# # Reworked kernel tail: merging of the scattered expert rows, last down-projection scatter, final norm and output stores

A Trainium2 kernel in raw Bass, reviewed for correctness before it was run.

## The reference

~~~python
import jax
import jax.numpy as jnp
from jax import lax
import numpy as np
D_MODEL = 1024
BATCH = 1
SEQ = 256
DEPTH = 2
GRID_W = 64
N_MIXERS = 2
NORM_EPS = 1e-6
ROPE_THETA = 10000.0
RET_HEADS = 4
RET_DK = 256
RET_DV = 512
RET_QK = RET_HEADS * RET_DK
RET_V = RET_HEADS * RET_DV
RET_CHUNK = 128
ATT_HEADS = 8
ATT_KV_HEADS = 2
ATT_HD = 128
ATT_GROUP = ATT_HEADS // ATT_KV_HEADS
ATT_Q = ATT_HEADS * ATT_HD
ATT_KV = ATT_KV_HEADS * ATT_HD
Q_BLOCK = 128
D_FF = 2816
N_EXPERTS = 8
TOP_K = 2
D_FF_EXPERT = 3584
kernel_name = 'hybrid_retention_gqa_moe_adaln_encoder'
def rmsnorm(x, g):
    x32 = x.astype(jnp.float32)
    y = x32 * lax.rsqrt(jnp.mean(x32 * x32, axis=-1, keepdims=True) + NORM_EPS)
    return y.astype(x.dtype) * g
def modulate(h, shift, scale):
    return h * (1 + scale[:, None, :]) + shift[:, None, :]
def rope_1d(x, pos):
    d = x.shape[-1]
    freqs = ROPE_THETA ** (-jnp.arange(0, d // 2, dtype=jnp.float32) * 2.0 / d)
    ang = pos[:, None] * freqs[None, :]
    cos = jnp.cos(ang)[None, :, None, :].astype(x.dtype)
    sin = jnp.sin(ang)[None, :, None, :].astype(x.dtype)
    x1, x2 = jnp.split(x, 2, axis=-1)
    return jnp.concatenate([x1 * cos - x2 * sin, x1 * sin + x2 * cos], axis=-1)
def axial_rope(x, row, col):
    half = x.shape[-1] // 2
    return jnp.concatenate([rope_1d(x[..., :half], row), rope_1d(x[..., half:], col)], axis=-1)
def grid_positions(seq_len):
    rows = seq_len // GRID_W
    row = jnp.repeat(jnp.arange(rows, dtype=jnp.float32), GRID_W)
    col = jnp.tile(jnp.arange(GRID_W, dtype=jnp.float32), rows)
    return row, col
def chunk_retention(q, k, v, gamma, include_diag):
    bsz, seq, heads, dk = q.shape
    dv = v.shape[-1]
    n = seq // RET_CHUNK
    log_g = jnp.log(gamma)
    idx = jnp.arange(RET_CHUNK, dtype=jnp.float32)
    diff = idx[:, None] - idx[None, :]
    mask = diff >= 0 if include_diag else diff > 0
    d_intra = jnp.where(mask[None], jnp.exp(jnp.maximum(diff, 0.0)[None] * log_g[:, None, None]), 0.0).astype(q.dtype)
    xi = jnp.exp((idx[:, None] + 1.0) * log_g[None, :]).astype(q.dtype)
    zeta = jnp.exp((RET_CHUNK - 1.0 - idx[:, None]) * log_g[None, :]).astype(q.dtype)
    chunk_decay = jnp.exp(RET_CHUNK * log_g).astype(q.dtype)
    qc = q.reshape(bsz, n, RET_CHUNK, heads, dk)
    kc = k.reshape(bsz, n, RET_CHUNK, heads, dk)
    vc = v.reshape(bsz, n, RET_CHUNK, heads, dv)
    scores = jnp.einsum('bnihd,bnjhd->bnhij', qc, kc) * d_intra[None, None]
    y_intra = jnp.einsum('bnhij,bnjhe->bnihe', scores, vc)
    def step(state, inp):
        q_i, k_i, v_i = inp
        y_cross = jnp.einsum('bihd,bhde->bihe', q_i, state) * xi[None, :, :, None]
        state = state * chunk_decay[None, :, None, None] + jnp.einsum('bjhd,bjhe->bhde', k_i * zeta[None, :, :, None], v_i)
        return state, y_cross
    xs = (jnp.moveaxis(qc, 1, 0), jnp.moveaxis(kc, 1, 0), jnp.moveaxis(vc, 1, 0))
    state0 = jnp.zeros((bsz, heads, dk, dv), q.dtype)
    _, y_cross = lax.scan(step, state0, xs)
    y = y_intra + jnp.moveaxis(y_cross, 0, 1)
    return y.reshape(bsz, seq, heads, dv)
def retention_mixer(h, w_in, decay_logit, gn_g, w_out, row, col):
    bsz, seq, _ = h.shape
    proj = h @ w_in
    q, k, v, g = jnp.split(proj, [RET_QK, 2 * RET_QK, 2 * RET_QK + RET_V], axis=-1)
    q = axial_rope(q.reshape(bsz, seq, RET_HEADS, RET_DK), row, col)
    k = axial_rope(k.reshape(bsz, seq, RET_HEADS, RET_DK), row, col) * (RET_DK ** -0.5)
    v = v.reshape(bsz, seq, RET_HEADS, RET_DV)
    gamma = jax.nn.sigmoid(decay_logit.astype(jnp.float32))
    fwd = chunk_retention(q, k, v, gamma[0], True)
    bwd = jnp.flip(chunk_retention(jnp.flip(q, 1), jnp.flip(k, 1), jnp.flip(v, 1), gamma[1], False), 1)
    y = (fwd + bwd).astype(jnp.float32)
    mu = jnp.mean(y, axis=-1, keepdims=True)
    var = jnp.mean(jnp.square(y - mu), axis=-1, keepdims=True)
    y = ((y - mu) * lax.rsqrt(var + NORM_EPS)).reshape(bsz, seq, RET_V).astype(h.dtype) * gn_g
    return (jax.nn.silu(g) * y) @ w_out
def gqa_mixer(h, w_qkv, q_norm_g, k_norm_g, w_out, row, col):
    bsz, seq, _ = h.shape
    proj = h @ w_qkv
    q, k, v = jnp.split(proj, [ATT_Q, ATT_Q + ATT_KV], axis=-1)
    q = axial_rope(rmsnorm(q.reshape(bsz, seq, ATT_HEADS, ATT_HD), q_norm_g), row, col)
    k = axial_rope(rmsnorm(k.reshape(bsz, seq, ATT_KV_HEADS, ATT_HD), k_norm_g), row, col)
    v = v.reshape(bsz, seq, ATT_KV_HEADS, ATT_HD)
    nb = seq // Q_BLOCK
    qb = q.reshape(bsz, nb, Q_BLOCK, ATT_KV_HEADS, ATT_GROUP, ATT_HD).transpose(1, 0, 2, 3, 4, 5)
    scale = ATT_HD ** -0.5
    def block(q_blk):
        s = jnp.einsum('bqkgd,bskd->bkgqs', q_blk, k).astype(jnp.float32) * scale
        p = jax.nn.softmax(s, axis=-1).astype(v.dtype)
        return jnp.einsum('bkgqs,bskd->bqkgd', p, v)
    o = lax.map(block, qb)
    o = o.transpose(1, 0, 2, 3, 4, 5).reshape(bsz, seq, ATT_Q)
    return o @ w_out
def swiglu(h, w_gate, w_up, w_down):
    return (jax.nn.silu(h @ w_gate) * (h @ w_up)) @ w_down
def moe_swiglu(h, w_router, b_router, w_gate, w_up, w_down):
    logits = (h @ w_router).astype(jnp.float32) + b_router.astype(jnp.float32)
    top_v, top_i = lax.top_k(logits, TOP_K)
    top_w = jax.nn.softmax(top_v, axis=-1)
    combine = jnp.sum(jax.nn.one_hot(top_i, N_EXPERTS, dtype=jnp.float32) * top_w[..., None], axis=-2).astype(h.dtype)
    out = jnp.zeros_like(h)
    for e in range(N_EXPERTS):
        out = out + combine[..., e:e + 1] * swiglu(h, w_gate[e], w_up[e], w_down[e])
    return out
def setup_inputs(seed: int = 0) -> dict:
    key = jax.random.key(seed)
    ks = iter(jax.random.split(key, 40))
    D = D_MODEL
    def nrm(shape, scale):
        return jax.random.normal(next(ks), shape, jnp.float32) * scale
    def gain(n):
        return 1.0 + nrm((n,), 0.02)
    a = 5.0 + jnp.arange(RET_HEADS, dtype=jnp.float32)
    base_logit = jnp.log(2.0 ** a - 1.0)
    inp = {}
    inp['x'] = nrm((BATCH, SEQ, D), 1.0)
    inp['c'] = nrm((BATCH, D), 1.0)
    inp['l0_ada_w'] = nrm((D, 6 * D), 0.5 * D ** -0.5)
    inp['l0_ada_b'] = nrm((6 * D,), 0.01)
    inp['l0_norm1_g'] = gain(D)
    inp['l0_norm2_g'] = gain(D)
    inp['l0_ret_w_in'] = nrm((D, 2 * RET_QK + 2 * RET_V), D ** -0.5)
    inp['l0_ret_decay_logit'] = base_logit[None, :] + nrm((2, RET_HEADS), 0.01)
    inp['l0_ret_gn_g'] = gain(RET_V)
    inp['l0_ret_w_out'] = nrm((RET_V, D), RET_V ** -0.5)
    inp['l0_ffn_w_gate'] = nrm((D, D_FF), D ** -0.5)
    inp['l0_ffn_w_up'] = nrm((D, D_FF), D ** -0.5)
    inp['l0_ffn_w_down'] = nrm((D_FF, D), D_FF ** -0.5)
    inp['l1_ada_w'] = nrm((D, 6 * D), 0.5 * D ** -0.5)
    inp['l1_ada_b'] = nrm((6 * D,), 0.01)
    inp['l1_norm1_g'] = gain(D)
    inp['l1_norm2_g'] = gain(D)
    inp['l1_attn_w_qkv'] = nrm((D, ATT_Q + 2 * ATT_KV), D ** -0.5)
    inp['l1_attn_q_norm_g'] = gain(ATT_HD)
    inp['l1_attn_k_norm_g'] = gain(ATT_HD)
    inp['l1_attn_w_out'] = nrm((ATT_Q, D), ATT_Q ** -0.5)
    inp['l1_moe_w_router'] = nrm((D, N_EXPERTS), D ** -0.5)
    inp['l1_moe_b_router'] = nrm((N_EXPERTS,), 0.01)
    inp['l1_moe_w_gate'] = nrm((N_EXPERTS, D, D_FF_EXPERT), D ** -0.5)
    inp['l1_moe_w_up'] = nrm((N_EXPERTS, D, D_FF_EXPERT), D ** -0.5)
    inp['l1_moe_w_down'] = nrm((N_EXPERTS, D_FF_EXPERT, D), D_FF_EXPERT ** -0.5)
    inp['final_ada_w'] = nrm((D, 2 * D), 0.5 * D ** -0.5)
    inp['final_ada_b'] = nrm((2 * D,), 0.01)
    inp['final_norm_g'] = gain(D)
    return inp
def reference(x, c, l0_ada_w, l0_ada_b, l0_norm1_g, l0_norm2_g, l0_ret_w_in, l0_ret_decay_logit, l0_ret_gn_g, l0_ret_w_out, l0_ffn_w_gate, l0_ffn_w_up, l0_ffn_w_down, l1_ada_w, l1_ada_b, l1_norm1_g, l1_norm2_g, l1_attn_w_qkv, l1_attn_q_norm_g, l1_attn_k_norm_g, l1_attn_w_out, l1_moe_w_router, l1_moe_b_router, l1_moe_w_gate, l1_moe_w_up, l1_moe_w_down, final_ada_w, final_ada_b, final_norm_g):
    seq = x.shape[1]
    row, col = grid_positions(seq)
    c_act = jax.nn.silu(c)
    layers = [
        (l0_ada_w, l0_ada_b, l0_norm1_g, l0_norm2_g,
         (l0_ret_w_in, l0_ret_decay_logit, l0_ret_gn_g, l0_ret_w_out),
         (l0_ffn_w_gate, l0_ffn_w_up, l0_ffn_w_down)),
        (l1_ada_w, l1_ada_b, l1_norm1_g, l1_norm2_g,
         (l1_attn_w_qkv, l1_attn_q_norm_g, l1_attn_k_norm_g, l1_attn_w_out),
         (l1_moe_w_router, l1_moe_b_router, l1_moe_w_gate, l1_moe_w_up, l1_moe_w_down)),
    ]
    for i in range(DEPTH):
        ada_w, ada_b, n1, n2, mix_p, ffn_p = layers[i]
        mod = c_act @ ada_w + ada_b
        sh1, sc1, g1, sh2, sc2, g2 = jnp.split(mod, 6, axis=-1)
        h = modulate(rmsnorm(x, n1), sh1, sc1)
        if i % N_MIXERS == 0:
            m = retention_mixer(h, *mix_p, row, col)
        else:
            m = gqa_mixer(h, *mix_p, row, col)
        x = x + g1[:, None, :] * m
        h = modulate(rmsnorm(x, n2), sh2, sc2)
        if i % 2 == 0:
            f = swiglu(h, *ffn_p)
        else:
            f = moe_swiglu(h, *ffn_p)
        x = x + g2[:, None, :] * f
    fmod = c_act @ final_ada_w + final_ada_b
    fsh, fsc = jnp.split(fmod, 2, axis=-1)
    return modulate(rmsnorm(x, final_norm_g), fsh, fsc)
_drawn_inputs = setup_inputs
def setup_inputs(seed=0):
    import zlib
    import numpy as np
    out = dict(_drawn_inputs(seed))
    spreads = {}
    factors = {'l0_ada_b': 3.97,
     'l0_norm1_g': 5.802,
     'l0_norm2_g': 5.995,
     'l0_ret_gn_g': 6.686,
     'l1_ada_b': 4.733,
     'l1_norm1_g': 8.0,
     'l1_norm2_g': 18.632,
     'l1_attn_q_norm_g': 8.0,
     'l1_attn_k_norm_g': 8.0,
     'l1_moe_b_router': 29.209,
     'final_ada_b': 4.39,
     'final_norm_g': 7.756}
    for name, (base, spread) in spreads.items():
        noise = np.random.default_rng([zlib.crc32(name.encode()), seed]).standard_normal(out[name].shape)
        drawn = base * np.exp(spread * noise) if base else spread * noise
        out[name] = jnp.asarray(drawn.astype(out[name].dtype))
    for name, factor in factors.items():
        out[name] = (out[name] * factor).astype(out[name].dtype)
    return out
~~~

## The kernel before

This version passed the check below.

Parts that the change does not touch are left out, as marked.

~~~python
from contextlib import ExitStack
import numpy as np
import concourse.bass as bass
from concourse import mybir
P = 128
D = 1024
SEQ = 256
TT = SEQ // P
KT = D // P
GRID_W = 64
RH, RDK, RDV = 4, 256, 512
RQK, RV = RH * RDK, RH * RDV
W_IN = 2 * RQK + 2 * RV
AH, AKV, AHD = 8, 2, 128
QKV = (AH + 2 * AKV) * AHD
FF = 2816
E = 8
FE = 3584
EPS = 1e-6
ROPE_THETA = 10000.0
F32 = mybir.dt.float32
F32R = mybir.dt.float32r
I32 = mybir.dt.int32
U32 = mybir.dt.uint32
ALU = mybir.AluOpType
ACT = mybir.ActivationFunctionType
AX = mybir.AxisListType
UW = 2048
RING = 6
HRING = 3
CB = 512
U_RET = 0
N_IN = W_IN // CB
U_ROUT = U_RET + 2 * N_IN
FCH = 256
N_FF = FF // FCH
OUT_ORDER = ((0, 0), (0, 1), (0, 2), (1, 0), (1, 1), (1, 2), (0, 3), (1, 3))
U_FF = U_ROUT + 2 * (RV // CB)
U_QKV = U_FF + 3 * N_FF
QKV_ORDER = (2, 0, 1)
AQ_BANK = (7, 3, 2, 3, 2)
O_BANK = (7, 3, 7, 3, 7, 3, 7, 4)
QKV_BANK = ((0, 1), (2, 4), (0, 1))
U_AOUT = U_QKV + 2 * (QKV // CB)
U_MOE = U_AOUT + 2 * (D // CB)
ECH = 512
N_EC = FE // ECH
UNITS_ITEM = 6 * N_EC
U_END = U_MOE + E * UNITS_ITEM
SLOTS = 128
NOWHERE = 4096
N_TAB = 16
AC = 512
AK = KT // 2
A_IN = 8
A_FIN = A_IN
A_L1 = A_FIN + 4
A_FF = A_L1
A_AT = A_FF + N_FF - 1
A_END = A_AT + 2
HALF = D // 2
C_ID = 0
C_ONE = C_ID + P
C_EPS = C_ONE + P
C_TRI = C_EPS + 8
C_IOTA = C_TRI + P
C_RC = C_IOTA + P
C_RS = C_RC + TT * 2 * 64
C_AC = C_RS + TT * 2 * 64
C_AS = C_AC + TT * 2 * 32
C_N = C_AS + TT * 2 * 32
# ... lines 72 to 98 left out
def encoder(nc, x, l0_ada_w, l0_ada_b, l0_norm2_g, l0_ret_w_in, l0_ret_decay_logit,
# ... lines 100 to 104 left out
    with ctx:
# ... lines 106 to 114 left out
        def sem(name):
            return ctx.enter_context(nc.semaphore(name))
# ... lines 117 to 155 left out
        R = top[0]
        KW = 256
# ... lines 158 to 239 left out
        bank = ctx.enter_context(nc.psum_tensor("bank", [P, 8, 512], F32))
        fin_dram = nc.dram_tensor("fin_rows", [1, 2 * D], F32, kind="Internal").ap()
        h_dram = nc.dram_tensor("h_rows", [SEQ, D], F32, kind="Internal").ap()
        y_dram = nc.dram_tensor("y_rows", [2 * SEQ, D], F32, kind="Internal").ap()
# ... lines 244 to 395 left out
        def pre_sum(half):
            return hs[:, :, half * HALF:(half + 1) * HALF]
        def rows(w):
            return w.rearrange("(k p) n -> p k n", p=P)
        def bcast(v, n):
            return v.partition_broadcast(P)
        w_in_v, w_out_v = rows(l0_ret_w_in), rows(l0_ret_w_out)
        fg_v, fu_v, fd_v = rows(l0_ffn_w_gate), rows(l0_ffn_w_up), rows(l0_ffn_w_down)
        qkv_v, ao_v = rows(l1_attn_w_qkv), rows(l1_attn_w_out)
        mg_v = l1_moe_w_gate.rearrange("e (k p) n -> e p k n", p=P)
        mu_v = l1_moe_w_up.rearrange("e (k p) n -> e p k n", p=P)
        md_v = l1_moe_w_down.rearrange("e (k p) n -> e p k n", p=P)
        COL_BANK = (4, 3)
        def hi_e(b):
            i = (b - U_MOE) % 6
            return hi[:, (i + 1) % HRING, :] if i < HRING else (hi_m, hi_h, hi_r)[i - HRING][:, :]
        def hi_o(k):
            return (hi_h[:, :], hi_n[:, :], hi[:, 2, :], hi[:, 0, :])[k]
        block = ctx.enter_context(nc.Block())
        @block.sync
        def _(sp):
            sp.sem_inc(w_used, RING)
            for i in range(2):
                sp.sem_inc(a_free[i], 1)
            sp.sem_inc(a_sum, 2)
# ... lines 421 to 435 left out
            def load_pair(b, k0, cols, more=0):
                sp.wait_ge(w_used, b + more + 1)
                dst_ap = stage[:, b % RING, :].rearrange("p (k g n) -> p k g n", k=4, g=2)
                for g, wv in enumerate((fg_v, fu_v)):
                    sp.dma_start(dst_ap[:, :, g, :], wv[:, k0:k0 + 4, cols]).then_inc(w_load[b % RING], 16)
            def load_ada(c, half, w, bias, col, more=0):
                sp.wait_ge(a_free[half], c + 1 + more)
                sp.dma_start(ada_w[:, half], rows(w)[:, AK * half:AK * half + AK, bass.ds(col, AC)]).then_inc(a_load[half], 16)
                if half == 0:
                    sp.dma_start(ada_b[0:1, :], bias.unsqueeze(0)[:, bass.ds(col, AC)]).then_inc(a_load[half], 16)
            def load_pre(half, k):
                src = rows(l0_ada_w)[:, k, 0:2 * D].rearrange("p (s n) -> p s n", s=2)
# ... lines 448 to 453 left out
            for t in range(TT):
                sp.dma_start(xs[:, t, :], xv[:, t, :]).then_inc(x_in[t], 16)
            load_pre(0, 0)
            sp.dma_start(cst[:, 0:C_TRI], consts[:, 0:C_TRI]).then_inc(const_in, 16)
            for k in range(1, KT):
                load_pre(0, k)
            first = stage[:, 0, :].rearrange("p (k n) -> p k n", k=4)
            sp.dma_start(first[:, 0:2, :], w_in_v[:, 0:2, 0:CB]).then_inc(w_first, 16)
            sp.sem_inc(w_load[0], 16)
            sp.dma_start(first[:, 2:4, :], w_in_v[:, 2:4, 0:CB]).then_inc(w_load[0], 16)
            load_in(1)
            for u, ks in ((2, range(0, 2)), (3, range(2, 8))):
# ... lines 466 to 541 left out
            load_ada(A_AT + 1, 1, l1_ada_w, l1_ada_b, (A_AT + 1 - A_L1) * AC)
            chunks(0, 0, 5, N_EC)
            sp.wait_ge(r_meta, 1)
            passes = sp.value_load(meta[0:1, 2 * N_TAB:2 * N_TAB + 1], min_val=E, max_val=E + 3)
            with sp.Fori(1, passes) as w:
                e = sp.value_load(meta[0:1, bass.ds(w, 1)], min_val=0, max_val=E - 1)
                before = sp.value_load(meta[0:1, bass.ds(w - 1, 1)], min_val=0, max_val=E - 1)
                load_gate_up(e, U_MOE - 2, slice(0, ECH), w * UNITS_ITEM)
                load_down(before, U_MOE + 2, 4 * (N_EC - 1), w * UNITS_ITEM)
                chunks(e, w * UNITS_ITEM, 1, N_EC)
            last = sp.value_load(meta[0:1, bass.ds(passes - 1, 1)], min_val=0, max_val=E - 1)
            load_down(last, U_MOE - 2, 4 * (N_EC - 1), passes * UNITS_ITEM)
            sp.wait_ge(stored, 32)
        @block.gpsimd
        def _(pool):
            nc.gpsimd.memset(ada_b[:, :], 0.0).then_inc(b_zero, 1)
            n_link = [0]
            def link(ins):
                n_link[0] += 1
                ins.then_inc(p_link, 1)
                pool.wait_ge(p_link, n_link[0])
            pool.dma_start(declog[:, :], l0_ret_decay_logit.rearrange("a b -> (a b)").partition_broadcast(P)).then_inc(aux_in, 16)
            pool.wait_ge(p_sum, 2)
            pool.dma_start(gn[:, :], l0_ret_gn_g.partition_broadcast(P)).then_inc(aux_in, 16)
            pool.dma_start(dst[:, :, :], dist.rearrange("p (s n) -> p s n", s=2)).then_inc(aux_in, 16)
# ... lines 567 to 588 left out
            for h in range(RH):
                pool.wait_ge(proj_out, 3 + 8 + h + 1)
                for t in range(TT):
                    g = proj[:, 8 + h, t, :]
                    nc.gpsimd.tensor_tensor(g, g, gn[:, h * RDV:(h + 1) * RDV], ALU.mult).then_inc(gate_done, 1)
            pool.wait_ge(sc_done, 1)
            pool.dma_start(normg[:, :], l0_norm2_g.partition_broadcast(P)).then_inc(g_in, 16)
# ... lines 596 to 612 left out
            pool.dma_start(normg[:, :], l1_norm2_g.partition_broadcast(P)).then_inc(g_in, 16)
            pool.wait_ge(resid, 3 * 4)
            pool.dma_start(mods[:, 0, 0, :], fin_dram[0, 0:D].partition_broadcast(P)).then_inc(row_in, 16)
            pool.dma_start(mods[:, 0, 1, :], fin_dram[0, D:2 * D].partition_broadcast(P)).then_inc(row_in, 16)
            pool.wait_ge(scale_done, 4)
            pool.dma_start(normg[:, :], final_norm_g.partition_broadcast(P)).then_inc(g_in, 16)
            pool.wait_ge(r_mm, 1)
            nc.gpsimd.memset(moe[:, :, :], 0.0).then_inc(m_zero, 1)
            yv = y_dram.rearrange("(r t p) d -> r p t d", r=2, p=P)
            pool.wait_ge(m_zero, 1)
            for r in range(2):
                pool.dma_start(yv[r], moe[:, :, :]).then_inc(y_zero, 16)
            pool.wait_ge(hrow_out, 32)
            pool.wait_ge(r_meta, 1)
            passes = pool.value_load(meta[0:1, 2 * N_TAB:2 * N_TAB + 1], min_val=E, max_val=E + 3)
            pool.wait_ge(put_done, 1)
            link(nc.gpsimd.tensor_scalar(snext[:, 0:1], ix[:, 16:17], float(NOWHERE), None, ALU.add))
            nc.gpsimd.tensor_copy(sidx[:, 0:1], snext[:, 0:1]).then_inc(sidx_done, 1)
            pool.wait_ge(y_zero, 32)
            with pool.Fori(1, passes) as w:
                e = pool.value_load(meta[0:1, bass.ds(w, 1)], min_val=0, max_val=E - 1)
                pool.wait_ge(put_done, w)
                pool.wait_ge(sidx_done, w)
                nc.gpsimd.tensor_copy(snext[:, 0:1], ix[:, bass.ds(e, 1)]).then_inc(snext_done, 1)
                nc.gpsimd.tensor_copy(gidx[:, 0:1], ix[:, 8:9]).then_inc(gidx_done, 1)
                pool.wait_ge(gidx_done, w)
                pool.wait_ge(g_tr, w)
                pool.wait_ge(snext_done, w * 2 - 1)
                pool.sem_inc(grow_free, 1)
                nc.gpsimd.indirect_dma_start(out=grow[:, :], out_offset=None, in_=h_dram[:, :],
                                             in_offset=bass.IndirectOffsetOnAxis(ap=gidx[:, 0:1].bitcast(U32), axis=0)
                                             ).then_inc(grow_in, 16)
                nc.gpsimd.tensor_scalar(snext[:, 0:1], snext[:, 0:1], float(NOWHERE), None, ALU.add).then_inc(snext_done, 1)
                pool.wait_ge(dn_out, w)
                pool.sem_inc(y_go, 1)
# ... lines 648 to 652 left out
                pool.wait_ge(snext_done, w * 2)
                pool.sem_inc(y_sent, 1)
                nc.gpsimd.tensor_copy(sidx[:, 0:1], snext[:, 0:1]).then_inc(sidx_done, 1)
            pool.wait_ge(g_tr, passes)
            pool.sem_inc(grow_free, 1)
            pool.wait_ge(scale_done, 5)
            m = pool.value_load(meta[0:1, 2 * N_TAB + 1:2 * N_TAB + 2], min_val=0, max_val=3) * UNITS_ITEM
            for t in range(TT):
                for r, dst_ap in enumerate((moe[:, t, :], ysec[t][:, :])):
                    pool.wait_ge(w_used, m + (RING + U_END - 36 + 6 * (2 * t + r)))
                    pool.sem_inc(y_go, 1)
                    pool.dma_start(dst_ap, yv[r, :, t, :]).then_inc(y_in, 16)
                pool.wait_ge(y_in, 32 * t + 32)
                nc.gpsimd.tensor_scalar(moe[:, t, :], moe[:, t, :], rsm[:, t, 5, 2:3], None, ALU.mult)
                link(nc.gpsimd.tensor_scalar(ysec[t][:, :], ysec[t][:, :], rsm[:, t, 5, 3:4], None, ALU.mult))
                nc.gpsimd.tensor_tensor(moe[:, t, :], moe[:, t, :], ysec[t][:, :], ALU.add).then_inc(y_sum, 1)
        @block.scalar
        def _(act):
            n_link = [0]
            def link(ins):
                n_link[0] += 1
                ins.then_inc(s_link, 1)
                act.wait_ge(s_link, n_link[0])
            def high(b, more=0, occ=0):
                act.wait_ge(w_load[b % RING], 32 * (b // RING + 1) + occ * 32)
                if b not in (U_FF + 1, U_QKV + 1):
                    act.wait_ge(w_used, RING + b - HRING + 1 + more)
                nc.scalar.copy(hi_of(b), stage[:, b % RING, :]).then_inc(hi_done, 1)
# ... lines 681 to 686 left out
            def mod_at(col):
                return mods[:, :, :, :].rearrange("p a b d -> p (a b d)")[:, bass.ds(col, AC)]
            def norm(s, after=(0, 0), tiles=(0, 1)):
                if s != 3 and tiles[0] == 0:
                    nc.scalar.activation(warm[:, s:s + 1], eps, ACT.Sqrt)
                for t in tiles:
                    if after[t]:
                        act.wait_ge(resid, after[t])
                    nc.scalar.activation((squares1 if s == 1 else squares)[:, t, :], xs[:, t, :], ACT.Square,
                                         accum_out=ssq[:, t:t + 1]).then_inc(s_link, 1)
                n_link[0] += len(tiles)
                for i, t in enumerate(tiles):
                    act.wait_ge(s_link, n_link[0] - len(tiles) + 1 + i)
                    nc.scalar.activation(root[:, t:t + 1], ssq[:, t:t + 1], ACT.Sqrt, scale=1.0 / D, bias=eps).then_inc(root_done, 1)
            def high_T(s, tiles=(0, 1)):
                for i in range(2 * tiles[0], 2 * tiles[-1] + 2):
# ... lines 703 to 710 left out
            for t in range(TT):
# ... lines 712 to 715 left out
                act.wait_ge(s_link, n_link[0])
                nc.scalar.activation(root[:, t:t + 1], ssq[:, t:t + 1], ACT.Sqrt, scale=1.0 / D, bias=eps).then_inc(root_done, 1)
            for t in range(TT):
                act.wait_ge(p_rstd, t + 1)
                nc.scalar.activation(xr[:, t, :], xs[:, t, :], ACT.Copy, scale=rstd[:, t:t + 1]).then_inc(xr_done, 1)
            act.wait_ge(xr_tr, 1)
            for n, b in enumerate((5, 6, 3, 7)):
                nc.scalar.copy((xT0, xT1)[n // 2][:, 2 * (n % 2):2 * (n % 2) + 2, :],
                               bank[:, b, :].rearrange("p (k n) -> p k n", k=2)).then_inc(xT_out, 1)
            def high_pre(half):
                act.wait_ge(p_col, half + 1)
                act.wait_ge(xT_out, 4)
                for k in range(AK):
                    j = AK * half + k
                    nc.scalar.activation(hT_hi[:, j, :], (xT0, xT1)[half][:, k, :], ACT.Identity, scale=pm[:, 1, j:j + 1],
                                         bias=pm[:, 0, j:j + 1]).then_inc(h0_hi, 1)
            PAIRS = [(0, 1), (2, 4), (5, 6)]
            def take_chunk(cc):
# ... lines 734 to 760 left out
            for u in range(4, 2 * N_IN + 1):
# ... lines 762 to 770 left out
                if u == 6:
                    act.wait_ge(aux_in, 48)
                    link(nc.scalar.activation(decexp[:, :], declog[:, :], ACT.Exp, scale=-1.0))
                    nc.scalar.activation(decln[:, :], decexp[:, :], ACT.Ln, bias=1.0).then_inc(ln_done, 1)
                if u == 10:
                    for h in range(RH):
# ... lines 777 to 784 left out
            def g_roots(h):
                act.wait_ge(mv_done, h + 1)
                i = slice(2 * h, 2 * h + 2)
                nc.scalar.activation(groot[:, i], gmv[:, i, 1], ACT.Sqrt, bias=eps).then_inc(groot_done, 1)
            def y_take(h):
                act.wait_ge(y_done, 2 * h + 2)
# ... lines 791 to 823 left out
                act.wait_ge(a_out, 1 + A_FIN + a + 1)
                act.dma_start(fin_dram[0:1, a * AC:(a + 1) * AC], finrow[0:1, :]).then_inc(row_out, 16)
            nc.scalar.copy(ones_r[:, :], ones)
            ada_high(A_FIN)
            high(U_ROUT + 6)
            fin_take(0)
            ada_high(A_FIN + 1)
            high(U_ROUT + 7)
            high(U_FF)
            high(U_FF + 1)
            fin_take(1)
            fin_take(2)
            def half_square(t, n):
                act.wait_ge(resid, 1 + 2 * t + n)
                cols = slice(n * CB, (n + 1) * CB)
                link(nc.scalar.activation(halfsq[:, :], xs[:, t, cols], ACT.Square, accum_out=gstat[:, t, n:n + 1]))
            nc.scalar.activation(warm[:, 1:2], eps, ACT.Sqrt)
            for t in range(TT):
                half_square(t, 0)
                link(nc.scalar.activation(gstat[:, 4 + t, 0:1], gstat[:, t, 0:1], ACT.Identity, scale=1.0 / D, bias=eps))
                half_square(t, 1)
                nc.scalar.activation(root[:, t:t + 1], gstat[:, t, 1:2], ACT.Sqrt, scale=1.0 / D,
                                     bias=gstat[:, 4 + t, 0:1]).then_inc(root_done, 1)
                high_T(1, (t,))
            def f_silu_step(cc):
                act.wait_ge(w_used, RING + U_FF + 2 if isinstance(cc, int) and cc == 0 else cc * 3 + (RING + U_FF + 1))
                act.wait_ge(f_act, cc)
                nc.scalar.activation(fsil[:, :, :], bank[:, 0:2, 0:FCH], ACT.Silu).then_inc(f_silu, 1)
            def f_high_act(cc, dst=faT_hi):
                act.wait_ge(f_tr, cc + 1)
                nc.scalar.copy(dst[:, :, :], bank[:, 2, :].rearrange("p (k n) -> p k n", k=2)).then_inc(f_hi, 1)
            def f_chunk(it, q, pair):
                b = U_FF + 2 + 3 * q
# ... lines 857 to 884 left out
            def head_roots(i):
                act.wait_ge(hsum, i + 1)
                hd = slice(AH, AH + AKV) if i == 0 else slice(4 * i - 4, 4 * i)
                nc.scalar.activation(ahs[:, :, 1, hd], ahs[:, :, 0, hd], ACT.Sqrt, scale=1.0 / AHD, bias=eps).then_inc(hroot, 1)
            def aq_take(i):
                act.wait_ge(aq_tr, i + 1)
# ... lines 891 to 913 left out
            def qkv_copy(i):
                n = QKV_ORDER[i]
                act.wait_ge(w_used, RING + U_QKV + 2 * i + 2)
                for t in range(TT):
                    nc.scalar.copy(qkv[:, t, n * CB:(n + 1) * CB], bank[:, QKV_BANK[i][t], :]).then_inc(qkv_out, 1)
            def qkv_squares(i):
                if i:
# ... lines 921 to 965 left out
            def copy_rows(t):
                act.wait_ge(h_ready, 2 * 3 + t + 1)
                act.dma_start(h_dram[t * P:(t + 1) * P, :], hs[:, t, :]).then_inc(hrow_out, 16)
                nc.scalar.copy(hh[:, t, :], hs[:, t, :]).then_inc(hh_done, 1)
            def high_e(b, more=0, occ=0):
                act.wait_ge(w_load[b % RING], 32 * (b // RING + 1) + occ * 32)
# ... lines 972 to 982 left out
            act.wait_ge(r_d, 1)
            nc.scalar.activation(rsm[:, :, 5, 0:1], rsm[:, :, 4, 0:1], ACT.Exp).then_inc(r_e, 1)
            high_e(U_MOE + 3)
            act.wait_ge(hl_done, 2)
# ... lines 987 to 998 left out
                    nc.scalar.copy(ix[:, 0:24], bank[:, 3, 0:24]).then_inc(put_done, 1)
                else:
                    act.wait_ge(gidx_done, w)
                    act.wait_ge(snext_done, w * 2)
                    nc.scalar.copy(ix[:, 0:9], bank[:, 3, 0:9]).then_inc(put_done, 1)
            def e_silu_step(n, used):
                act.wait_ge(w_used, used)
                act.wait_ge(e_act, n)
                nc.scalar.activation(esil[:, :], bank[:, 0, :], ACT.Silu).then_inc(e_silu, 1)
            def e_high_act(n, dst=eaT_hi):
                act.wait_ge(e_tr, n + 1)
                nc.scalar.copy(dst[:, :, :], bank[:, 2, :].rearrange("p (k n) -> p k n", k=4)).then_inc(e_hi, 1)
            def take_down(n):
                act.wait_ge(dn_w, n + 1)
                cols = slice(n * CB, (n + 1) * CB)
                nc.scalar.copy(dn_hi[:, cols], dnw[n][:, :]).then_inc(dn_hi_done, 1)
            def take_out(w, used):
                act.wait_ge(w_used, used)
                act.wait_ge(y_sent, w)
                nc.scalar.copy(yout[:, :], bank[:, 4:6, :].rearrange("p b n -> p (b n)")).then_inc(dn_out, 1)
            def chunk(b, n, more, occ):
                for k in range(4):
                    high_e(b + k, more, occ)
                e_high_act(n - 1)
                high_e(b + 4, more, occ)
                high_e(b + 5, more, occ)
                e_silu_step(n, more + (RING + b + 2))
            def middle(w, first=2):
# ... lines 1027 to 1058 left out
                b = U_MOE + 4
                for k in range(4):
                    high_e(b + k, m, o)
                take_out(w, m + (RING + U_MOE + 4))
                e_high_act(o)
                high_e(b + 4, m, o)
                high_e(b + 5, m, o)
                e_silu_step(o + 1, m + (RING + b + 2))
                take_index(w)
                middle(w)
            extra = act.value_load(meta[0:1, 2 * N_TAB + 1:2 * N_TAB + 2], min_val=0, max_val=3)
            m, o = extra * UNITS_ITEM, extra * N_EC
            chunk(U_END - 8, o + (E * N_EC - 1), m, o)
            high_e(U_END - 2, m, o)
            high_e(U_END - 1, m, o)
            act.wait_ge(put_tr, extra + (E + 1))
            nc.scalar.copy(ix[:, 30:31], bank[:, 3, SEQ:SEQ + 1])
            nc.scalar.copy(put[:, 0:SEQ], bank[:, 3, 0:SEQ]).then_inc(put_done, 1)
            e_high_act(o + (E * N_EC - 1), eaT2_hi)
            act.wait_ge(y_sent, extra + E)
            take_down(0)
            take_down(1)
            norm(4, (15, 16))
            ov = out.rearrange("a (t p) d -> p (a t) d", p=P)
            for t in range(TT):
                act.wait_ge(h_ready, 2 * 4 + t + 1)
                act.dma_start(ov[:, t, :], hs[:, t, :]).then_inc(stored, 16)
            act.wait_ge(stored, 32)
        @block.vector
        def _(dve):
            n_link = [0]
            def link(ins):
                n_link[0] += 1
                ins.then_inc(v_link, 1)
                dve.wait_ge(v_link, n_link[0])
            def low(b, more=0):
                dve.wait_ge(hi_done, b + 1 + more)
                nc.vector.tensor_tensor(lo[:, b % RING, :], stage[:, b % RING, :],
                                        hi_of(b).bitcast(F32), ALU.subtract).then_inc(lo_done, 1)
            def ada_low(c, more=0):
# ... lines 1099 to 1101 left out
            def ada(c, half, more=0, split=None):
# ... lines 1103 to 1118 left out
                dve.sem_inc(a_free[half], 1)
            def scale(s, took):
                m = mods[:, s % 2]
                dve.wait_ge(g_in, 16 * s)
                if took:
                    dve.wait_ge(a_out, 1 + took)
                nc.vector.scalar_tensor_tensor(out=m[:, 1, :], in0=m[:, 1, :], scalar=1.0, in1=normg[:, :],
                                               op0=ALU.add, op1=ALU.mult).then_inc(scale_done, 1)
            def norm(s, after=(0, 0)):
                m = mods[:, s % 2]
                dve.wait_ge(scale_done, s + 1)
                def scaled(t):
                    if after[t]:
                        dve.wait_ge(resid, after[t])
                    link(nc.vector.tensor_tensor(hs[:, t, :], xs[:, t, :], m[:, 1, :], ALU.mult))
                if s:
                    scaled(0)
                    scaled(1)
                for t in range(TT):
                    if s == 0:
                        scaled(t)
                    dve.wait_ge(root_done, 2 * s + t + 1)
                    link(nc.vector.reciprocal(rstd[:, t:t + 1], root[:, t:t + 1]))
                    nc.vector.scalar_tensor_tensor(out=hs[:, t, :], in0=hs[:, t, :], scalar=rstd[:, t:t + 1],
                                                   in1=m[:, 0, :], op0=ALU.mult, op1=ALU.add).then_inc(h_ready, 1)
            def low_T(s, tiles=(0, 1)):
                for i in range(2 * tiles[0], 2 * tiles[-1] + 2):
# ... lines 1146 to 1151 left out
            def residual(s, order, used):
                m = mods[:, s % 2, 2]
                for (n, t, src), u in zip(order, used):
# ... lines 1155 to 1159 left out
                    link(nc.vector.tensor_tensor(hs[:, t, cols], src, m[:, cols], ALU.mult))
                    nc.vector.tensor_tensor(xs[:, t, cols], xs[:, t, cols], hs[:, t, cols], ALU.add).then_inc(resid, 1)
            def pre(half, ks):
                acc = pre_sum(half)
# ... lines 1164 to 1546 left out
            def rows_low(t):
                dve.wait_ge(hh_done, t + 1)
                nc.vector.tensor_tensor(hl[:, t, :], hs[:, t, :], hh[:, t, :].bitcast(F32), ALU.subtract).then_inc(hl_done, 1)
            def low_e(b, more=0):
                dve.wait_ge(hi_done, b + 1 + more)
# ... lines 1552 to 1564 left out
            for step in range(4):
# ... lines 1566 to 1576 left out
                link(ins)
            nc.vector.tensor_tensor(rsm[:, :, 8, :], rsm[:, :, 6, :], rsm[:, :, 7, :], ALU.add).then_inc(r_sel, 1)
            nc.vector.tensor_tensor(rsm[:, :, 4, 0:1], rsm[:, :, 1, 1:2], rsm[:, :, 1, 0:1], ALU.subtract).then_inc(r_d, 1)
            rows_low(1)
            dve.wait_ge(r_rank, 1)
# ... lines 1582 to 1594 left out
            def low_gathered(w):
                dve.wait_ge(gath, w * 2 + 2)
                nc.vector.tensor_copy(hg_lo[:, :, :], bank[:, 4:6, :].rearrange("p b (k n) -> p (b k) n", k=4)).then_inc(hg_lo_done, 1)
            def e_mul(n, used):
                dve.wait_ge(w_used, used)
                dve.wait_ge(e_silu, n + 1)
                nc.vector.tensor_tensor(eact[:, :], bank[:, 1, :], esil[:, :], ALU.mult).then_inc(e_act, 1)
            def low_rows(w):
                dve.wait_ge(hg_hi_done, w + 1)
                nc.vector.tensor_tensor(hg_lo[:, :, :], bank[:, 6:8, :].rearrange("p b (k n) -> p (b k) n", k=4),
                                        hg_hi[:, :, :].bitcast(F32), ALU.subtract).then_inc(hg_lo_done, 1)
            def e_low_act(n, dst=eaT_lo, part=eaT_hi):
                dve.wait_ge(e_hi, n + 1)
                nc.vector.tensor_tensor(dst[:, :, :], bank[:, 2, :].rearrange("p (k n) -> p k n", k=4),
# ... lines 1609 to 1619 left out
            link(nc.vector.tensor_copy(rtab[q0, N_TAB:N_TAB + E], cst[q0, C_IOTA:C_IOTA + E]))
            link(nc.vector.tensor_scalar(rtab[q0, E:N_TAB], rflag[q0, 3, :], -1.0, float(N_TAB), ALU.mult, ALU.add))
            link(nc.vector.tensor_scalar(rtab[q0, E:N_TAB], rtab[q0, E:N_TAB], float(E - 1), None, ALU.min))
            link(nc.vector.tensor_scalar(rtab[q0, N_TAB + E:2 * N_TAB], rtab[q0, E:N_TAB], float(E), None, ALU.add))
            link(nc.vector.tensor_reduce(rtab[q0, 2 * N_TAB + 1:2 * N_TAB + 2], rflag[q0, 0, :], AX.X, ALU.add))
            link(nc.vector.tensor_scalar(rtab[q0, 2 * N_TAB:2 * N_TAB + 1], rtab[q0, 2 * N_TAB + 1:2 * N_TAB + 2], float(E), None, ALU.add))
            nc.vector.tensor_copy(meta[q0, 0:2 * N_TAB + 2], rtab[q0, 0:2 * N_TAB + 2]).then_inc(r_meta, 1)
            def weigh_down(n):
                dve.wait_ge(dn_part, n + 1)
                cols = slice(n * CB, (n + 1) * CB)
                nc.vector.scalar_tensor_tensor(out=dnw[n][:, :], in0=bank[:, 4 + n, :], scalar=ix[:, 30:31],
                                               in1=mods[:, 1, 2, cols], op0=ALU.mult, op1=ALU.mult).then_inc(dn_w, 1)
            def low_down(n):
                dve.wait_ge(dn_hi_done, n + 1)
                cols = slice(n * CB, (n + 1) * CB)
                nc.vector.tensor_tensor(dn_lo[:, cols], dnw[n][:, :], dn_hi[:, cols].bitcast(F32),
                                        ALU.subtract).then_inc(dn_done, 1)
            def chunk(b, n, more):
                low_e(b, more)
                e_mul(n - 1, more + (RING + b - 2))
                for k in range(1, 4):
                    low_e(b + k, more)
                e_low_act(n - 1)
                low_e(b + 4, more)
                low_e(b + 5, more)
            def middle(w):
                with dve.Fori(2, N_EC - 1) as j:
                    chunk(U_MOE + 4, w * N_EC + j, w * UNITS_ITEM + j * 6 - 6)
            choose(pick_next, slice(1, 2)).then_inc(pick_done, 1)
            for t in range(TT):
# ... lines 1650 to 1711 left out
                e_low_act(o)
                low_e(b + 4, m)
                low_e(b + 5, m)
                middle(w)
            col = dve.value_load(meta[0:1, bass.ds(passes + (N_TAB - 1), 1)], min_val=0, max_val=2 * E - 1)
            dve.wait_ge(put_tr, passes)
            last = dve.value_load(meta[0:1, bass.ds(passes - 1, 1)], min_val=0, max_val=E - 1)
            for t in range(TT):
                nc.vector.tensor_copy(tokv[:, t, 9:10], comb[:, t, bass.ds(last, 1)])
            choose(pick, bass.ds(col, 1)).then_inc(pick_done, 1)
            extra = dve.value_load(meta[0:1, 2 * N_TAB + 1:2 * N_TAB + 2], min_val=0, max_val=3)
            m, o = extra * UNITS_ITEM, extra * N_EC
            chunk(U_END - 8, o + (E * N_EC - 1), m)
            low_e(U_END - 2, m)
            e_mul(o + (E * N_EC - 1), m + (RING + U_END - 4))
            low_e(U_END - 1, m)
            e_low_act(o + (E * N_EC - 1), eaT2_lo, eaT2_hi)
            m = mods[:, 1, 2]
            for t in range(TT):
                dve.wait_ge(y_sum, t + 1)
                ins = nc.vector.tensor_tensor(moe[:, t, :], moe[:, t, :], m, ALU.mult)
                link(ins)
                link(nc.vector.tensor_tensor(xs[:, t, :], xs[:, t, :], moe[:, t, :], ALU.add))
            dve.wait_ge(put_done, extra + (E + 1))
            def add_down(i):
                n, t = i // 2, i % 2
                cols = slice(n * CB, (n + 1) * CB)
                dve.wait_ge(scat, i + 1)
                nc.vector.tensor_tensor(xs[:, t, cols], xs[:, t, cols], bank[:, (6, 4)[t] + n, :], ALU.add).then_inc(resid, 1)
            weigh_down(0)
            low_down(0)
            weigh_down(1)
            add_down(0)
            low_down(1)
            for i in range(1, 4):
                add_down(i)
            norm(4, (15, 16))
        @block.tensor
        def _(pe):
            mm = nc.tensor.matmul
            def ada_sum(c, more=0):
                pe.wait_ge(a_acc, c + 1 + more)
                pe.wait_ge(a_out, c + 1 + more)
                mm(bank[:, 3, :], ones, ada_acc[:, c % 2, :], start=True, stop=True).then_inc(a_sum, 1)
            def ada_split_sum(c, more=0):
                pe.wait_ge(a_lo, split_count(c, more))
                pe.wait_ge(a_out, c + 1 + more)
                mm(bank[:, 3, :], ones_r[:, :], high_sum(c, more), start=True, stop=False)
                mm(bank[:, 3, :], ones_r[:, :], ada_lo[:, c % 2, :], start=False, stop=True).then_inc(a_sum, 1)
            def keep_busy(n, b):
                for _ in range(n):
                    mm(bank[:, b, 0:P], ones, ident, start=True, stop=True)
            def turn(s, tiles=(0, 1), halves=None):
                for i in range(2 * tiles[0], 2 * tiles[-1] + 2):
                    t, g = i // 2, i % 2
                    if halves is not None and g == 0:
                        pe.wait_ge(h_half, halves + t + 1)
                    else:
                        pe.wait_ge(h_ready, 2 * s + t + 1)
                    for k in range(4):
                        kt = 4 * g + k
# ... lines 1773 to 1831 left out
            PAIRS = [(0, 1), (2, 4), (5, 6)]
# ... lines 1833 to 1875 left out
            OUT = [(0, 1), (6, 7)]
# ... lines 1877 to 2107 left out
            mm(bank[:, 2, 16:24], ones, rsm[:, 0, 8, :], start=True, stop=False)
            mm(bank[:, 2, 16:24], ones, rsm[:, 1, 8, :], start=False, stop=True).then_inc(r_rank, 1)
            def gather(w):
                pe.wait_ge(pick_done, w + 1)
# ... lines 2112 to 2122 left out
            def index_rows(w):
# ... lines 2124 to 2126 left out
                ins.then_inc(put_tr, 1)
            def turn_pick(ready):
                pe.wait_ge(pick_done, ready)
                for t in range(TT):
                    nc.tensor.transpose(bank[:, 3, t * P:(t + 1) * P], pick[:, t, :].bitcast(F32), ident)
# ... lines 2132 to 2156 left out
            def e_down_last(b, more, n):
                pe.wait_ge(e_lo, n + 1)
                parts = [unit_e(b + g, 2, more) for g in range(2)]
                for c2 in range(2):
                    cols = slice(c2 * CB, (c2 + 1) * CB)
                    for k in range(4):
                        h, l = parts[k // 2]
                        ins = three(bank[:, 4 + c2, :], eaT2_hi[:, k, :], eaT2_lo[:, k, :], h[:, k % 2, cols], l[:, k % 2, cols],
                                    False, k == 3)
                    ins.then_inc(dn_part, 1)
            def scatter():
                pe.wait_ge(put_done, extra + (E + 1))
                for n in range(2):
                    pe.wait_ge(dn_done, n + 1)
                    cols = slice(n * CB, (n + 1) * CB)
                    for t in range(TT):
                        mm(bank[:, (6, 4)[t] + n, :], put[:, t * P:(t + 1) * P], dn_hi[:, cols], start=True, stop=False)
                        mm(bank[:, (6, 4)[t] + n, :], put[:, t * P:(t + 1) * P], dn_lo[:, cols], start=False, stop=True).then_inc(scat, 1)
            def e_half(b, j, more):
                for g in range(2):
                    h, l = unit_e(b + 2 * j + g, 4, more)
                    for k in range(4):
                        ins = three(bank[:, j, :], hg_hi[:, 4 * g + k, :], hg_lo[:, 4 * g + k, :], h[:, k, :], l[:, k, :],
                                    g == 0 and k == 0, g == 1 and k == 3)
                    ins.then_inc(w_used, 1)
            def first_half():
                h, l = unit_e(U_MOE, 4, 0)
                for k in range(4):
                    mm(bank[:, 0, :], hg_hi[:, k, :], h[:, k, :], start=(k == 0), stop=False)
                    mm(bank[:, 0, :], hg_hi[:, k, :], l[:, k, :], start=False, stop=False)
# ... lines 2187 to 2194 left out
            def e_gate_up(b, more, n):
                pe.wait_ge(e_act, n)
                e_half(b, 0, more)
                e_half(b, 1, more)
            def chunk(b, n, more):
                e_gate_up(b, more, n)
                e_down_step(b + 4, more, n - 1, False, False)
# ... lines 2202 to 2258 left out
_INS = ['x', 'c', 'l0_ada_w', 'l0_ada_b', 'l0_norm1_g', 'l0_norm2_g', 'l0_ret_w_in', 'l0_ret_decay_logit',
# ... lines 2260 to 2263 left out
def kernel(**inputs):
# ... lines 2265 to 2272 left out
    for name, a in given.items():
        arrays[f"in_{name}"] = a
        args.append(nc.dram_tensor(f"in_{name}", a.shape, mybir.dt.from_np(a.dtype), kind="ExternalInput").ap())
    out = nc.dram_tensor("out_0", (1, SEQ, D), F32, kind="ExternalOutput").ap()
# ... lines 2277 to 2280 left out
~~~

## The change

The change shortens the tail after the last expert pass. Weighting and summing the scattered expert rows moves from GPSIMD to ScalarE and VectorE and is interleaved with the last weight units, so GPSIMD only issues the four row loads. The second half of the last down-projection goes through one fp32 matmul instead of a high/low pair. The final norm is computed per half row as each residual half lands, and the output leaves in three stores from two queues.

~~~diff
--- before.py
+++ after.py
@@ -404,8 +404,9 @@
         qkv_v, ao_v = rows(l1_attn_w_qkv), rows(l1_attn_w_out)
         mg_v = l1_moe_w_gate.rearrange("e (k p) n -> e p k n", p=P)
         mu_v = l1_moe_w_up.rearrange("e (k p) n -> e p k n", p=P)
         md_v = l1_moe_w_down.rearrange("e (k p) n -> e p k n", p=P)
+        ov = out.rearrange("a (t p) d -> p (a t) d", p=P)
         COL_BANK = (4, 3)
         def hi_e(b):
             i = (b - U_MOE) % 6
             return hi[:, (i + 1) % HRING, :] if i < HRING else (hi_m, hi_h, hi_r)[i - HRING][:, :]
@@ -550,9 +551,11 @@
                 load_down(before, U_MOE + 2, 4 * (N_EC - 1), w * UNITS_ITEM)
                 chunks(e, w * UNITS_ITEM, 1, N_EC)
             last = sp.value_load(meta[0:1, bass.ds(passes - 1, 1)], min_val=0, max_val=E - 1)
             load_down(last, U_MOE - 2, 4 * (N_EC - 1), passes * UNITS_ITEM)
-            sp.wait_ge(stored, 32)
+            sp.wait_ge(h_half, 4 + TT)
+            sp.dma_start(ov[:, 1, 0:CB], hs[:, 1, 0:CB]).then_inc(stored, 16)
+            sp.wait_ge(stored, 48)
         @block.gpsimd
         def _(pool):
             nc.gpsimd.memset(ada_b[:, :], 0.0).then_inc(b_zero, 1)
             n_link = [0]
@@ -661,12 +664,8 @@
                 for r, dst_ap in enumerate((moe[:, t, :], ysec[t][:, :])):
                     pool.wait_ge(w_used, m + (RING + U_END - 36 + 6 * (2 * t + r)))
                     pool.sem_inc(y_go, 1)
                     pool.dma_start(dst_ap, yv[r, :, t, :]).then_inc(y_in, 16)
-                pool.wait_ge(y_in, 32 * t + 32)
-                nc.gpsimd.tensor_scalar(moe[:, t, :], moe[:, t, :], rsm[:, t, 5, 2:3], None, ALU.mult)
-                link(nc.gpsimd.tensor_scalar(ysec[t][:, :], ysec[t][:, :], rsm[:, t, 5, 3:4], None, ALU.mult))
-                nc.gpsimd.tensor_tensor(moe[:, t, :], moe[:, t, :], ysec[t][:, :], ALU.add).then_inc(y_sum, 1)
         @block.scalar
         def _(act):
             n_link = [0]
             def link(ins):
@@ -832,17 +831,17 @@
             high(U_FF)
             high(U_FF + 1)
             fin_take(1)
             fin_take(2)
-            def half_square(t, n):
-                act.wait_ge(resid, 1 + 2 * t + n)
+            def part_square(ready, t, n):
+                act.wait_ge(resid, ready)
                 cols = slice(n * CB, (n + 1) * CB)
                 link(nc.scalar.activation(halfsq[:, :], xs[:, t, cols], ACT.Square, accum_out=gstat[:, t, n:n + 1]))
             nc.scalar.activation(warm[:, 1:2], eps, ACT.Sqrt)
             for t in range(TT):
-                half_square(t, 0)
+                part_square(1 + 2 * t, t, 0)
                 link(nc.scalar.activation(gstat[:, 4 + t, 0:1], gstat[:, t, 0:1], ACT.Identity, scale=1.0 / D, bias=eps))
-                half_square(t, 1)
+                part_square(2 + 2 * t, t, 1)
                 nc.scalar.activation(root[:, t:t + 1], gstat[:, t, 1:2], ACT.Sqrt, scale=1.0 / D,
                                      bias=gstat[:, 4 + t, 0:1]).then_inc(root_done, 1)
                 high_T(1, (t,))
             def f_silu_step(cc):
@@ -1007,12 +1006,11 @@
                 nc.scalar.activation(esil[:, :], bank[:, 0, :], ACT.Silu).then_inc(e_silu, 1)
             def e_high_act(n, dst=eaT_hi):
                 act.wait_ge(e_tr, n + 1)
                 nc.scalar.copy(dst[:, :, :], bank[:, 2, :].rearrange("p (k n) -> p k n", k=4)).then_inc(e_hi, 1)
-            def take_down(n):
-                act.wait_ge(dn_w, n + 1)
-                cols = slice(n * CB, (n + 1) * CB)
-                nc.scalar.copy(dn_hi[:, cols], dnw[n][:, :]).then_inc(dn_hi_done, 1)
+            def take_down():
+                act.wait_ge(dn_w, 1)
+                nc.scalar.copy(dn_hi[:, 0:CB], dnw[0][:, :]).then_inc(dn_hi_done, 1)
             def take_out(w, used):
                 act.wait_ge(w_used, used)
                 act.wait_ge(y_sent, w)
                 nc.scalar.copy(yout[:, :], bank[:, 4:6, :].rearrange("p b n -> p (b n)")).then_inc(dn_out, 1)
@@ -1067,24 +1065,36 @@
                 take_index(w)
                 middle(w)
             extra = act.value_load(meta[0:1, 2 * N_TAB + 1:2 * N_TAB + 2], min_val=0, max_val=3)
             m, o = extra * UNITS_ITEM, extra * N_EC
+            def first_rows(t):
+                act.wait_ge(y_in, 32 * t + 32)
+                nc.scalar.activation(moe[:, t, :], moe[:, t, :], ACT.Copy, scale=rsm[:, t, 5, 2:3]).then_inc(y_sum, 1)
+            first_rows(0)
             chunk(U_END - 8, o + (E * N_EC - 1), m, o)
             high_e(U_END - 2, m, o)
             high_e(U_END - 1, m, o)
+            first_rows(1)
             act.wait_ge(put_tr, extra + (E + 1))
             nc.scalar.copy(ix[:, 30:31], bank[:, 3, SEQ:SEQ + 1])
             nc.scalar.copy(put[:, 0:SEQ], bank[:, 3, 0:SEQ]).then_inc(put_done, 1)
             e_high_act(o + (E * N_EC - 1), eaT2_hi)
+            nc.scalar.activation(warm[:, 4:5], eps, ACT.Sqrt)
             act.wait_ge(y_sent, extra + E)
-            take_down(0)
-            take_down(1)
-            norm(4, (15, 16))
-            ov = out.rearrange("a (t p) d -> p (a t) d", p=P)
-            for t in range(TT):
-                act.wait_ge(h_ready, 2 * 4 + t + 1)
-                act.dma_start(ov[:, t, :], hs[:, t, :]).then_inc(stored, 16)
-            act.wait_ge(stored, 32)
+            take_down()
+            for n in range(2):
+                for t in range(TT):
+                    part_square(13 + 2 * n + t, t, n)
+                    if n == 0:
+                        link(nc.scalar.activation(gstat[:, 4 + t, 0:1], gstat[:, t, 0:1], ACT.Identity, scale=1.0 / D, bias=eps))
+                    else:
+                        nc.scalar.activation(root[:, t:t + 1], gstat[:, t, 1:2], ACT.Sqrt, scale=1.0 / D,
+                                             bias=gstat[:, 4 + t, 0:1]).then_inc(root_done, 1)
+            act.wait_ge(h_ready, 2 * 4 + 1)
+            act.dma_start(ov[:, 0, :], hs[:, 0, :]).then_inc(stored, 16)
+            act.wait_ge(h_ready, 2 * 4 + 2)
+            act.dma_start(ov[:, 1, CB:2 * CB], hs[:, 1, CB:2 * CB]).then_inc(stored, 16)
+            act.wait_ge(stored, 48)
         @block.vector
         def _(dve):
             n_link = [0]
             def link(ins):
@@ -1628,13 +1638,21 @@
                 dve.wait_ge(dn_part, n + 1)
                 cols = slice(n * CB, (n + 1) * CB)
                 nc.vector.scalar_tensor_tensor(out=dnw[n][:, :], in0=bank[:, 4 + n, :], scalar=ix[:, 30:31],
                                                in1=mods[:, 1, 2, cols], op0=ALU.mult, op1=ALU.mult).then_inc(dn_w, 1)
-            def low_down(n):
-                dve.wait_ge(dn_hi_done, n + 1)
-                cols = slice(n * CB, (n + 1) * CB)
-                nc.vector.tensor_tensor(dn_lo[:, cols], dnw[n][:, :], dn_hi[:, cols].bitcast(F32),
+            def low_down():
+                dve.wait_ge(dn_hi_done, 1)
+                nc.vector.tensor_tensor(dn_lo[:, 0:CB], dnw[0][:, :], dn_hi[:, 0:CB].bitcast(F32),
                                         ALU.subtract).then_inc(dn_done, 1)
+            def sum_rows(t):
+                dve.wait_ge(y_sum, t + 1)
+                dve.wait_ge(y_in, 32 * t + 32)
+                link(nc.vector.scalar_tensor_tensor(out=moe[:, t, :], in0=ysec[t][:, :], scalar=rsm[:, t, 5, 3:4], in1=moe[:, t, :],
+                                                    op0=ALU.mult, op1=ALU.add))
+            def gate_rows(t):
+                link(nc.vector.tensor_tensor(moe[:, t, :], moe[:, t, :], mods[:, 1, 2], ALU.mult))
+            def add_rows(t):
+                link(nc.vector.tensor_tensor(xs[:, t, :], xs[:, t, :], moe[:, t, :], ALU.add))
             def chunk(b, n, more):
                 low_e(b, more)
                 e_mul(n - 1, more + (RING + b - 2))
                 for k in range(1, 4):
@@ -1720,33 +1738,50 @@
                 nc.vector.tensor_copy(tokv[:, t, 9:10], comb[:, t, bass.ds(last, 1)])
             choose(pick, bass.ds(col, 1)).then_inc(pick_done, 1)
             extra = dve.value_load(meta[0:1, 2 * N_TAB + 1:2 * N_TAB + 2], min_val=0, max_val=3)
             m, o = extra * UNITS_ITEM, extra * N_EC
-            chunk(U_END - 8, o + (E * N_EC - 1), m)
-            low_e(U_END - 2, m)
-            e_mul(o + (E * N_EC - 1), m + (RING + U_END - 4))
-            low_e(U_END - 1, m)
-            e_low_act(o + (E * N_EC - 1), eaT2_lo, eaT2_hi)
-            m = mods[:, 1, 2]
-            for t in range(TT):
-                dve.wait_ge(y_sum, t + 1)
-                ins = nc.vector.tensor_tensor(moe[:, t, :], moe[:, t, :], m, ALU.mult)
-                link(ins)
-                link(nc.vector.tensor_tensor(xs[:, t, :], xs[:, t, :], moe[:, t, :], ALU.add))
+            b, n = U_END - 8, o + (E * N_EC - 1)
+            low_e(b, m)
+            e_mul(n - 1, m + (RING + b - 2))
+            low_e(b + 1, m)
+            sum_rows(0)
+            low_e(b + 2, m)
+            gate_rows(0)
+            low_e(b + 3, m)
+            e_low_act(n - 1)
+            add_rows(0)
+            low_e(b + 4, m)
+            low_e(b + 5, m)
+            low_e(b + 6, m)
+            e_mul(n, m + (RING + b + 4))
+            low_e(b + 7, m)
+            e_low_act(n, eaT2_lo, eaT2_hi)
+            sum_rows(1)
+            gate_rows(1)
+            add_rows(1)
             dve.wait_ge(put_done, extra + (E + 1))
             def add_down(i):
                 n, t = i // 2, i % 2
                 cols = slice(n * CB, (n + 1) * CB)
                 dve.wait_ge(scat, i + 1)
                 nc.vector.tensor_tensor(xs[:, t, cols], xs[:, t, cols], bank[:, (6, 4)[t] + n, :], ALU.add).then_inc(resid, 1)
+            def out_scale_part(t, n):
+                cols = slice(n * CB, (n + 1) * CB)
+                dve.wait_ge(resid, 13 + 2 * n + t)
+                link(nc.vector.tensor_tensor(hs[:, t, cols], xs[:, t, cols], mods[:, 0, 1, cols], ALU.mult))
             weigh_down(0)
-            low_down(0)
+            low_down()
             weigh_down(1)
             add_down(0)
-            low_down(1)
-            for i in range(1, 4):
-                add_down(i)
-            norm(4, (15, 16))
+            add_down(1)
+            out_scale_part(0, 0)
+            add_down(2)
+            add_down(3)
+            out_scale_part(0, 1)
+            seam_shift(4, 0)
+            out_scale_part(1, 0)
+            out_scale_part(1, 1)
+            seam_shift(4, 1)
         @block.tensor
         def _(pe):
             mm = nc.tensor.matmul
             def ada_sum(c, more=0):
@@ -2165,14 +2200,15 @@
                                     False, k == 3)
                     ins.then_inc(dn_part, 1)
             def scatter():
                 pe.wait_ge(put_done, extra + (E + 1))
-                for n in range(2):
-                    pe.wait_ge(dn_done, n + 1)
-                    cols = slice(n * CB, (n + 1) * CB)
-                    for t in range(TT):
-                        mm(bank[:, (6, 4)[t] + n, :], put[:, t * P:(t + 1) * P], dn_hi[:, cols], start=True, stop=False)
-                        mm(bank[:, (6, 4)[t] + n, :], put[:, t * P:(t + 1) * P], dn_lo[:, cols], start=False, stop=True).then_inc(scat, 1)
+                pe.wait_ge(dn_done, 1)
+                for t in range(TT):
+                    mm(bank[:, (6, 4)[t], :], put[:, t * P:(t + 1) * P], dn_hi[:, 0:CB], start=True, stop=False)
+                    mm(bank[:, (6, 4)[t], :], put[:, t * P:(t + 1) * P], dn_lo[:, 0:CB], start=False, stop=True).then_inc(scat, 1)
+                pe.wait_ge(dn_w, 2)
+                for t in range(TT):
+                    mm(bank[:, (7, 5)[t], :], put[:, t * P:(t + 1) * P].bitcast(F32), dnw[1][:, :], start=True, stop=True).then_inc(scat, 1)
             def e_half(b, j, more):
                 for g in range(2):
                     h, l = unit_e(b + 2 * j + g, 4, more)
                     for k in range(4):
~~~

## The check

The check is the build for the chip, then a run in the instruction-level simulator with its race detector on. The run must end, and the outputs must be finite and agree with the reference within bounds. The ways it can end:

A. it passes
B. a data race: two accesses to the same memory (SBUF, PSUM or DRAM) that nothing orders, a PSUM bank conflict among them
C. a semaphore race: a wait that different increments can meet, or an increment or clear that is not ordered with a wait and can change what the wait sees
D. deadlock or hang: instructions wait on each other for ever, whether the build finds the cycle, the simulator stops, or the run times out
E. NaN or inf turns up in an output or on the way
F. wrong values: finite, but they differ from the reference by more than the check allows
G. a read of memory that was never written or still holds another tile's data, or an access out of bounds
H. the build refuses the kernel: no space, an operand or instruction that the hardware rules do not allow, or a check of the builder such as low-precision accumulation
I. the chip stops the program with an error

## The review, before the run

**Residual and norm counts.** Three earlier residuals give `resid` 12. `add_down(i)` raises it to 13+i with i = 2n+t, which matches `part_square(13 + 2 * n + t, t, n)` and the wait in `out_scale_part`. The two `root_done` increments come in order t=0, t=1, as before. Half sums combine as sqrt(s1/D + (s0/D + eps)), the form already used for norm 1, and each step is linked.

**Scatter banks.** n=0 uses banks 6 and 4, n=1 uses 7 and 5, matching `bank[:, (6, 4)[t] + n, :]`. Bank 4 is rewritten only after `dn_done` 1, which follows `weigh_down(0)`. Bank 5 is rewritten only after `pe.wait_ge(dn_w, 2)`, when `weigh_down(1)` has read it. `add_down` waits on `scat` i+1 in the same order. No bank is shared at the same time. `put` bitcast to F32 against fp32 `dnw[1]` is legal and exact enough.

**VectorE order.** The unrolled chunk keeps the old sequence: b = U_END-8, `e_mul(n, m + (RING + b + 4))` equals the former U_END-4, and units b+6 and b+7 are the former U_END-2 and U_END-1. `sum_rows`, `gate_rows` and `add_rows` are linked. `mods[:, 0, 1]` no longer has a direct `scale_done` wait here, but GPSIMD waits for `scale_done` 5 before issuing the row loads, and VectorE waits on those loads.

**Stores.** Three DMAs add 48 to `stored`, and both waiters ask for all 48. `h_half` 4+TT and `h_ready` 10 fit `turn`, where half 0 is covered by `h_half`. The body of `seam_shift` is not shown; its use for s=4 looks consistent.

**Deadlock.** `first_rows(0)` needs loads gated at RING+U_END-36 and -30 (plus m). ScalarE has already passed unit U_END-9 there, so PE can reach those counts. `first_rows(1)` needs RING+U_END-18, also reachable. No cycle found.

**Aliasing.** `halfsq`, `gstat` and `dnw` live in a layout that is not shown. ScalarE writes `halfsq` from `resid` 13, and VectorE writes `hs` after `scat` 2. PE may still be reading `put` and `dnw[1]` then. If those overlap, a data race follows. Nothing visible says they do.

**Row-load semaphore `y_in`, the least trusted place.** Four GPSIMD DMAs add 16 each. The old loop ran `pool.wait_ge(y_in, 32 * t + 32)` before moving on, so the t=1 loads were issued only after both t=0 loads had landed. That wait is gone. The only gates left in the loop are `w_used` at RING+U_END-36, -30, -24 and -18 (plus m).

The new waiters are `act.wait_ge(y_in, 32 * t + 32)` and the same wait in `sum_rows`. ScalarE reaches `first_rows(0)` just before unit U_END-8. The t=1 loads are released by `w_used` at RING+U_END-24 and -18, which do not depend on `first_rows(0)`. All four DMAs can therefore be in flight while a consumer waits for 32.

A value of 32 can come from the two t=0 loads, or from one t=0 load plus one t=1 load, or from partial counts. The Trainium skill's DMA page says that DMAs on one queue are not ordered in completion, and warns against two in-flight DMAs sharing a semaphore with a partial wait. `sem_inc(y_go, 1)` marks the issue, not the landing, so it does not help.

Elsewhere the kernel avoids this: `x_in[t]`, `w_load[b % RING]` and `w_first` are separate, and `y_zero` is awaited at its total. In simulated time the t=0 rows probably land long before, so values would be right. The detector can still object to the ambiguous wait. It would pass if same-queue DMAs count as ordered.

A 34%, B 9%, C 48%, D 2%, E 1%, F 2%, G 2%, H 1%, I 1%

Forecast: C

## The result

The version failed with a semaphore race.

~~~text
SemaphoreRace: Activation (I-2163) waits for semaphore $248 y_in >= 32, which can be met by Pool (I-1254) (incremented it to 16), Pool (I-1259) (incremented it to 32) and also by Pool (I-1264) (incremented it to 48), Pool (I-1269) (incremented it to 64): on hardware the wait may pass after either.
~~~

## The repair

A later version passed the same check. Against the failing version:

~~~diff
--- before.py
+++ after.py
@@ -659,18 +659,19 @@
             pool.wait_ge(g_tr, passes)
             pool.sem_inc(grow_free, 1)
             pool.wait_ge(scale_done, 5)
             m = pool.value_load(meta[0:1, 2 * N_TAB + 1:2 * N_TAB + 2], min_val=0, max_val=3) * UNITS_ITEM
             for t in range(TT):
                 for r, dst_ap in enumerate((moe[:, t, :], ysec[t][:, :])):
                     pool.wait_ge(w_used, m + (RING + U_END - 36 + 6 * (2 * t + r)))
                     pool.sem_inc(y_go, 1)
                     pool.dma_start(dst_ap, yv[r, :, t, :]).then_inc(y_in, 16)
+                pool.wait_ge(y_in, 32 * t + 32)
         @block.scalar
         def _(act):
             n_link = [0]
             def link(ins):
                 n_link[0] += 1
                 ins.then_inc(s_link, 1)
                 act.wait_ge(s_link, n_link[0])
             def high(b, more=0, occ=0):
                 act.wait_ge(w_load[b % RING], 32 * (b // RING + 1) + occ * 32)
~~~

## Why

The fault is a partial wait on a semaphore that four DMAs share, with no wait left for the first pair to land before the second is issued.

The failing version runs this unrolled loop on GPSIMD:

`pool.wait_ge(w_used, m + (RING + U_END - 36 + 6 * (2 * t + r)))`
`pool.sem_inc(y_go, 1)`
`pool.dma_start(dst_ap, yv[r, :, t, :]).then_inc(y_in, 16)`

Two values of `t` and two of `r` give four DMAs in code order. In the tool's count they raise `y_in` to 16 and 32 (t=0, into `moe[:, 0, :]` and `ysec[0]`), then to 48 and 64 (t=1). These are the four Pool instructions in the message, I-1254, I-1259, I-1264 and I-1269.

The reported waiter is on the Activation engine. `act.wait_ge(y_in, 32 * t + 32)` in `first_rows` asks for 32 only at t=0, so I-2163 is the wait in `first_rows(0)`. It should mean that both t=0 loads have landed. A count of 32 can also be reached with increments from the t=1 loads, and this is the ambiguity the tool names.

The old loop contained `pool.wait_ge(y_in, 32 * t + 32)` ahead of its own multiply. That line had two effects. It guarded the arithmetic on GPSIMD, and it kept GPSIMD from issuing the t=1 loads until both t=0 loads had landed. The change moved the arithmetic to ScalarE and VectorE and gave each a wait of its own. It deleted the GPSIMD line, and the second effect went with it.

The remaining gates do not replace it. With `RING` and `m` added, the loads wait for `w_used` at U_END-36, U_END-30, U_END-24 and U_END-18. Those counts record weight units used by the tensor engine, not row loads landed.

The wait in `first_rows(0)` on ScalarE does not hold the second pair back either. In its program `first_rows(0)` stands just before `chunk(U_END - 8, ...)`, so the units needed for the U_END-24 and U_END-18 gates have been prepared before it. The t=1 loads can be issued while ScalarE has yet to pass its wait for 32. `y_go` is incremented at issue and says nothing about landing.

`sum_rows(0)` on VectorE contains the same wait for 32 on `y_in`. It comes after a wait on `y_sum`, which `first_rows(0)` increments. The message does not name it, and nothing printed shows whether it would have been reported by itself.

The repair is one line, back at the end of the `t` loop: `pool.wait_ge(y_in, 32 * t + 32)`. At t=0 GPSIMD now stops until `y_in` is 32, when only the t=0 loads have been issued. The increments to 48 and 64 come after that. ScalarE or VectorE may still see 48 or 64 when it looks, but any value of at least 32 now implies that both t=0 loads are complete. This cures the fault and does not merely quiet the check.

At t=1 the same line waits for 64, the sum of all four increments. That wait was never ambiguous, so this trip does nothing for the race. The repair contains no other line.

Because the rest of the change is untouched and the later version passes, the scatter banks, the split norm, the three stores and the possible aliasing raised in the review drew no objection. A separate semaphore per `t`, with `y_go`, which no engine waits for, given up to make room, should also remove the fault (not run).

## On a chip

It could do harm on a chip: the page "DMA: Bandwidth & Descriptors" of the Trainium skill says that DMA engines finish independently, and that a wait can pass early when two DMAs in flight share a semaphore, with stale data observed. Here ScalarE could scale `moe[:, 0, :]` before the rows land, or a late load could overwrite the scaled rows, giving wrong output without an error. How often this would happen is not shown; the `w_used` thresholds of corresponding loads of the two pairs lie twelve weight units apart, but a late GPSIMD could find all four already met.

## The review in hindsight

The forecast was right. The deciding step was to treat the deleted GPSIMD wait as an ordering of issue: "the t=1 loads were issued only after both t=0 loads had landed. That wait is gone." The review then placed `first_rows(0)` after the units that release the t=1 loads, and listed "one t=0 load plus one t=1 load" as another way to 32. That is the tool's message in substance. It also saw that `y_go` marks issue only.

One condition was left open, and rightly so: "It would pass if same-queue DMAs count as ordered." The DMA page cited in the same passage says that completion on one queue is not ordered. What stayed open was how the detector models it, and the message shows that it does not count these loads as ordered.

## What to carry to other kernels

When work moves from the engine that issues DMAs to another engine, look at every wait deleted from the issuer: it may also have kept the next DMAs from being issued too early. For each wait below a semaphore's final total, list every increment that can be in flight at that moment and check that only the intended ones can reach the value. If later DMAs on that semaphore can already be in flight, make the issuer wait for the earlier count before it issues them, or give each group its own semaphore, awaited at that group's total. A gate on a progress counter that does not itself depend on a transfer does not show that the transfer has landed.
